# A change to a kernel

A Trainium2 kernel in raw Bass for eight cores. Each change is traced through the code before it is run; then its result is given, and at the end why.

## The inputs

From the reference program:

~~~python
D_MODEL = 2048
BATCH = 4
SEQ = 4096
DEPTH = 1
HEAD_DIM = 64
N_HEADS_SWA = 16
N_KV_SWA = 2
N_HEADS_FOX = 16
WINDOW = 128
BLOCK = 128
D_FF = 5632
CONV_WIDTH = 3
EPS = 1e-6
D_SWA = N_HEADS_SWA * HEAD_DIM
D_KV_SWA = N_KV_SWA * HEAD_DIM
D_FOX = N_HEADS_FOX * HEAD_DIM
D_MIX = D_SWA + D_FOX
D_IN = D_SWA + 2 * D_KV_SWA + 3 * D_FOX + N_HEADS_FOX
def setup_inputs(seed: int = 0) -> dict:
    key = jax.random.key(seed)
    ks = jax.random.split(key, 17)
    f32 = jnp.float32
    nrm = lambda k, shape, s: jax.random.normal(k, shape, f32) * s
    gain = lambda k, n: 1.0 + 0.05 * jax.random.normal(k, (DEPTH, n), f32)
    return {
        "x": jax.random.normal(ks[0], (BATCH, SEQ, D_MODEL), f32),
        "pre_mix_g": gain(ks[1], D_MODEL),
        "w_in": nrm(ks[2], (DEPTH, D_MODEL, D_IN), D_MODEL ** -0.5),
        "b_forget": 2.0 + 0.5 * jax.random.normal(ks[3], (DEPTH, N_HEADS_FOX), f32),
        "sinks": nrm(ks[4], (DEPTH, N_HEADS_SWA), 1.0),
        "grp_swa_g": gain(ks[5], D_SWA),
        "grp_fox_g": gain(ks[6], D_FOX),
        "w_out": nrm(ks[7], (DEPTH, D_MIX, D_MODEL), D_MIX ** -0.5),
        "post_mix_g": gain(ks[8], D_MODEL),
        "pre_ffn_g": gain(ks[9], D_MODEL),
        "w_up": nrm(ks[10], (DEPTH, D_MODEL, 2 * D_FF), D_MODEL ** -0.5),
        "conv_w": nrm(ks[11], (DEPTH, CONV_WIDTH, 2 * D_FF), CONV_WIDTH ** -0.5),
        "conv_b": nrm(ks[12], (DEPTH, 2 * D_FF), 0.02),
        "w_down": nrm(ks[13], (DEPTH, D_FF, D_MODEL), D_FF ** -0.5),
        "post_ffn_g": gain(ks[14], D_MODEL),
    }
~~~

## The kernel

This version passes the check below. Parts that the changes do not touch are left out, as marked.

~~~python
import numpy as np
from contextlib import ExitStack
import concourse.bass as bass
import concourse.mybir as mybir
from concourse.bass_utils import run_bass_kernel_spmd
F32 = mybir.dt.float32
BF16 = mybir.dt.bfloat16
AF = mybir.ActivationFunctionType
ALU = mybir.AluOpType
D = 2048
DIN = 4368
DFF = 5632
NH = 16
HD = 64
EPS = 1e-6
# ... lines 16 to 22 left out
def build_program():
    nc = bass.Bass("TRN2", target_bir_lowering=False)
    def din(name, shape):
        return nc.dram_tensor(name, list(shape), F32, kind="ExternalInput").ap()
    def scratch(name, shape, dt):
        return nc.dram_tensor(name, list(shape), dt, kind="Internal").ap()
# ... lines 29 to 32 left out
    w_out = din("w_out", [4, 128, 16, 512])
# ... lines 34 to 57 left out
    q_d = scratch("q_d", [8, 128, 2, NQ], BF16)
    qa_d = scratch("qa_d", [8, 128, NQ], BF16)
    ka_d = scratch("ka_d", [128, 8, 512], BF16)
    va_d = scratch("va_d", [8, 128, 4, 192], BF16)
# ... lines 62 to 67 stand in the diff
            return root.enter_context(nc.semaphore(name))
        BASE, END = 16512, 229344
        class Place:
            def __init__(self, start, stop):
                self.at, self.stop = start, stop
            def tile(self, name, shape, dt):
                size = (4 if dt == F32 else 2)
                for n in shape[1:]:
                    size *= n
                size = -(-size // 32) * 32
                assert self.at + size <= self.stop, (name, self.at, size, self.stop)
                t = nc.alloc_sbuf_tensor_at(name, list(shape), dt, offset=self.at)
                self.at += size
                return t
        def at(name, shape, dt, offset):
            return nc.alloc_sbuf_tensor_at(name, list(shape), dt, offset=offset)
        const = Place(BASE, END)
        identb = const.tile("identb", [128, 128], BF16)
        tri = const.tile("tri_s", [128, 128], BF16)
        onesb = const.tile("onesb", [128, 16], BF16)
        ggT = const.tile("ggT_s", [128, 16], F32)
        esink = const.tile("esink", [128, 8], F32)
        negb = const.tile("negb", [16, 1], F32)
        flag = const.tile("flag_s", [128, 2], F32)
        hm = const.tile("hm_s", [8, 1], F32)
        hone = const.tile("hone_s", [128, 8], F32)
        cwT = const.tile("cwT_s", [128, 2 * NFC, 3], F32)
        cbT = const.tile("cbT_s", [128, 2 * NFC], F32)
# ... lines 96 to 103 stand in the diff
        p = Place(C1, END)
        hTo = p.tile("hTo", [128, 16, NQ], BF16)
        hTx = p.tile("hTx", [128, 16, 2048], BF16)
        WX = p.at + 2 * 8192
# ... lines 108 to 126 left out
        t3 = p.tile("t3", [128, 3], BF16)
        tf = p.tile("tf", [128, 3], F32)
# ... lines 129 to 163 stand in the diff
        p = Place(X0, END)
        Wo = [p.tile(f"Wo{i}", [128, 16, 512], BF16) for i in range(4)]
        p = Place(A0 + 12320, END)
        mix = [p.tile(f"mix{i}", [128, D], F32) for i in range(4)]
        xs_m = [p.tile(f"xm{i}", [128, D], F32) for i in range(2)]
        h2 = [p.tile(f"h2{i}", [128, D], BF16) for i in range(2)]
# ... lines 170 to 175 stand in the diff
              + [at("Wd10", [128, 4, 512], BF16, X0 + 49216)])
        Wu = [at(f"Wu{i}", [128, 16, 2, 128], BF16, X0 + 16384 + 8192 * i) for i in range(3)]
        yt = [[at(f"yt{i}{j}", [128, 342], F32, X0 + 40960 + 1376 * (2 * i + j)) for j in range(2)] for i in range(3)]
        ev = [[at(f"ev{i}", [128, 512], F32, X0 + 40960 + 2048 * i) for i in range(3)]
# ... lines 180 to 186 left out
        x1l.append(p.tile("x1l1", [128, D], F32))
        ev.append([p.tile(f"ew{i}", [128, 512], F32) for i in range(6)])
        st = ExitStack()
        with st:
            bank = st.enter_context(nc.psum_tensor("bank", [128, 8, 512], F32))
# ... lines 192 to 195 left out
        const_in, constc_in, g_in, wc_in, sp_st, sp_in, fill_st, c_st = (
            sem(n) for n in ("const_in", "constc_in", "g_in", "wc_in", "sp_st", "sp_in", "fill_st", "c_st"))
        x_in = [sem(f"x_in{i}") for i in range(3)]
        w_in_s = [sem(f"w_in{i}") for i in range(3)]
        stg_st = [sem(f"stg_st{i}") for i in range(4)]
        vst_st = [sem(f"vst_st{i}") for i in range(2)]
        pe_tr, pe_mm, act_n, act_tr, act_ev, act_f, dve_n, dve_tr, dve_ev, dve_hb, dve_c = (
            sem(n) for n in ("pe_tr", "pe_mm", "act_n", "act_tr", "act_ev", "act_f", "dve_n", "dve_tr", "dve_ev",
                             "dve_hb", "dve_c"))
        kv_in = [[sem(f"kv_in{i}{j}") for j in range(4)] for i in range(2)]
        q_in = [sem(f"q_in{i}") for i in range(3)]
# ... lines 207 to 214 stand in the diff
        wu_in = [sem(f"wu_in{i}") for i in range(3)]
        wd_in = [sem(f"wd_in{i}") for i in range(11)]
        ev_st = [[sem(f"ev_st{i}") for i in range(5)], [sem(f"ew_st{i}") for i in range(6)]]
        pool_v, dve_neg = sem("pool_v"), sem("dve_neg")
# ... lines 219 to 226 stand in the diff
                             "pool_fin"))
        def end_stage(e, k):
            e.drain().then_inc(stage, 1)
            e.wait_ge(stage, 5 * (k + 1))
        QG = [(0, 412), (412, 412), (824, 412), (1236, 412), (1648, 408)]
# ... lines 232 to 239 left out
        jobs, prog_p = [], []
# ... lines 241 to 263 left out
                    add_job("v", j, t, b0)
        for kind in ("q", "qa"):
# ... lines 266 to 271 stand in the diff
            if j[0] == "v":
                return 4 + j[1]
# ... lines 274 to 279 left out
        def job_engine(n):
            if jobs[n][0] == "f":
                return "act"
            return "act" if n % 2 == 1 and jobs[n][0][0] != "c" else "dve"
# ... lines 284 to 306 left out
        units, unit_job, jobs_a = [], [], []
        last_u = {}
# ... lines 309 to 324 left out
        def job_of(u):
            return ("x" if u[0] == "d" else u[0], u[1], u[2])
        for n, u in enumerate(units):
            last_u[job_of(u)] = n
        aseq = []
# ... lines 330 to 337 left out
        n_v = tally([n for k, n in aseq if k == "V"])
        fin_a = [job_of(units[n]) for k, n in aseq if k == "V" and n == last_u[job_of(units[n])]]
# ... lines 340 to 349 left out
        n_mul = tally([n for n, u in enumerate(units) if u[0] in "wh"])
        last_s = {}
# ... lines 352 to 357 stand in the diff
        H_TILES = [0, 1, 2, 3, 4, 5, 7]
        def block_rows(s):
            return 8 if s == 4 else 128
        def block_place(s):
            n = s if s < 4 else s - 1
            return n // 4, n % 4
        prog_f, pend = [], []
        def emit(atom):
            prog_f.append(atom)
            for item in pend:
                item[0] -= 1
            while pend and min(i[0] for i in pend) <= 0:
                k = min(range(len(pend)), key=lambda q: (pend[q][0], q))
                prog_f.append(pend.pop(k)[1])
        def finish(s, lag_b, lag_t):
# ... lines 373 to 379 stand in the diff
                for nt in range(4):
                    for s in blocks:
                        emit(("op", s, nt))
# ... lines 383 to 416 left out
        prods, f_bank, f_prev, ring = [], {}, {}, 0
        in_bank = [None] * 8
        def use(key, b):
            prods.append(key)
# ... lines 421 to 428 stand in the diff
                for tb in range(8):
# ... lines 430 to 432 left out
        n_pf = tally(prods)
# ... lines 434 to 439 left out
        n_up = tally([a for a in prog_f if a[0] == "up"])
        n_dn = tally([k for k in prods if k[0] == "dn"])
        n_fn = tally([a[1:] for a in prog_f if a[0] == "fin"])
        n_x = tally([s for s in range(17)])
# ... lines 444 to 451 stand in the diff
                e.wait_ge(dve_p, n_op0[key[:3]])
            elif key[0] == "tr" and key[2] == 0:
                e.wait_ge(dve_ft, n_tr[key[1]])
            elif key[0] == "tr":
                e.wait_ge(act_ft, n_tr[key[1]])
            elif key[0] == "up":
                e.wait_ge(dve_y, n_y[key])
            else:
                e.wait_ge(dve_dn, n_dn[key])
# ... lines 461 to 554 left out
        def o_pair(j):
            b = 4 + 2 * obank[j]
            return bank[:, b, :], bank[:, b + 1, :]
# ... lines 558 to 603 left out
        def pe_values(e, n):
# ... lines 605 to 625 left out
            else:
                e.wait_ge(dve_m, n_mul[n])
                for hd, O in enumerate((OA, OB)):
# ... lines 629 to 632 left out
                    for ii in range(4):
                        for k in range(2):
                            c0 = 224 + 4 * ii + 2 * k
                            x = e.matmul(O[:, 8 + 2 * ii:10 + 2 * ii], lhsT=Va[:, ii, k, v], rhs=P[:, hd, c0:c0 + 2],
                                         start=(k == 0), stop=(k == 1))
            x.then_inc(pe_v, 1)
        def pe_a(e):
# ... lines 640 to 674 stand in the diff
                    s = a[1]
                    r = block_rows(s)
                    e.wait_ge(dve_h2, n_b[s])
                    for half in range(2):
                        key = a + (half,)
                        wait_f_evicted(e, f_prev[key])
# ... lines 681 to 685 left out
                elif a[0] == "up":
                    _, ps, fc, g = a
# ... lines 688 to 693 left out
                    for part in range(2):
                        key = a + (part,)
                        wait_f_evicted(e, f_prev[key])
                        B = bank[:, f_bank[key], :]
# ... lines 698 to 742 left out
        def act_p_stage(e):
            act_norm_p(e, 0)
            act_norm_p(e, 1)
            for a in prog_p:
# ... lines 747 to 756 left out
                elif a[0] == "job" and job_engine(a[1]) == "act":
# ... lines 758 to 780 left out
                    else:
# ... lines 782 to 785 left out
                        e.activation(out=stg[s][:, 0:w], in_=B[:, 0:w], func=AF.Copy,
                                     scale=0.125 if j[0][0] == "q" else 1.0).then_inc(act_ev, 1)
        def act_a_stage(e):
# ... lines 789 to 791 left out
            for n, u in enumerate(units):
# ... lines 793 to 797 left out
                if n >= 4:
                    e.wait_ge(pe_v, n_v[n - 4])
                S = s_pair(n)
                if kind in "xd":
                    c0 = b * 128 if kind == "d" else 0
                    e.activation(out=Pt[n % 4][:, :, c0:512], in_=S[:, :, c0:512], func=AF.Exp).then_inc(act_e, 1)
                else:
                    if n_mul[n] >= 2:
                        e.wait_ge(dve_m, n_mul[n] - 1)
                    if kind == "w":
                        e.activation(out=eta[:], in_=S, func=AF.Exp).then_inc(act_e, 1)
# ... lines 809 to 816 stand in the diff
            def gelu(a):
                n = n_up[a] - 1
# ... lines 819 to 829 stand in the diff
                    r = block_rows(s)
                    col = 32 if s == 4 else 2 * (s if s < 4 else s - 1)
                    x = n_x[s] - 1
                    e.wait_ge(pe_f, n_pf[a + (0,)])
                    if nt == 0 and x >= 4:
                        e.wait_ge(dve_h2, n_b[s - 4])
                        e.wait_ge(x1_st[x % 4], 16 * n_x1(s - 4))
                    e.activation(out=mix[x % 4][0:r, nt * 512:(nt + 1) * 512], in_=bank[0:r, f_bank[a + (0,)], :],
                                 func=AF.Identity, scale=rr[0:r, col:col + 1]).then_inc(act_p, 1)
                elif a[0] in ("a", "b"):
# ... lines 840 to 848 left out
                    e.activation(out=junk2[0:r, :], in_=mix[x % 4][0:r, :], func=AF.Square,
                                 accum_out=sth[0:r, k:k + 1])
                    act_root(e, sth[0:r, k:k + 1], sth[0:r, k + 1:k + 2], 1.0 / D, act_q)
                elif a[0] == "tr":
# ... lines 853 to 855 left out
                    T = tbank[:, f_bank[a + (1,)], :, :]
# ... lines 857 to 925 left out
        def dve_p_stage(e):
# ... lines 927 to 929 left out
            for a in prog_p:
# ... lines 931 to 950 left out
                elif a[0] == "ca":
                    e.wait_ge(sp_in, 16)
                    e.wait_ge(pool_z, 1)
                    e.tensor_tensor_scan(out=cs[:], data0=spc[:], data1=zc[:], initial=0.0, op0=ALU.add, op1=ALU.add)
# ... lines 955 to 961 stand in the diff
                    e.wait_ge(pe_mm, n + 1)
                    if j[0] == "c1":
                        e.tensor_copy(out=tf[:], in_=B[:, 0:3]).then_inc(dve_ev, 1)
# ... lines 965 to 979 left out
                    elif j[0] in ("va", "v"):
# ... lines 981 to 986 left out
                        e.tensor_copy(out=vst[s][:].rearrange("p b (k d) -> p b k d", d=64)[:, b0:4, 0:3:2, :],
                                      in_=B[:, b0 * 128:512].rearrange("p (b k d) -> p b k d", k=2, d=64)).then_inc(dve_ev, 1)
                    else:
                        s = (n_stg[n] - 1) % 4
                        if n_stg[n] > 4:
                            e.wait_ge(stg_st[s], stg_dmas[stg_order[n_stg[n] - 5]])
# ... lines 993 to 1033 stand in the diff
            vp = Va[:, :, 0:2, :].rearrange("p s b c -> p s (b c)")
            vx0, vx1 = (vx[:, q, :, :, :].rearrange("p s b c -> p s (b c)") for q in range(2))
            e.tensor_scalar(out=kp, in0=kx[:, 0, :, :], scalar1=flag[:, 0:1], scalar2=None, op0=ALU.mult)
            e.tensor_scalar(out=vp, in0=vx0, scalar1=flag[:, 0:1], scalar2=None, op0=ALU.mult)
            e.drain()
            e.scalar_tensor_tensor(out=kp[:, 1:4, :], in0=kx[:, 1, 1:4, :], scalar=flag[:, 1:2], in1=kp[:, 1:4, :],
                                   op0=ALU.mult, op1=ALU.add)
# ... lines 1041 to 1070 stand in the diff
            def product(a):
                _, ps, fc, g = a
                n = n_up[a] - 1
                e.wait_ge(act_g, n + 1)
                if ps == 0 and fc == 6 and g == 0:
                    for q in range(4):
                        e.wait_ge(x1_st[q], 64)
                    e.wait_ge(act_ft, 17)
                e.drain()
# ... lines 1080 to 1086 stand in the diff
                elif a[0] == "op":
                    _, s, nt = a
                    r = block_rows(s)
                    col = 33 if s == 4 else 2 * (s if s < 4 else s - 1) + 1
                    e.wait_ge(act_p, n_op0[a])
                    e.wait_ge(pe_f, n_pf[a + (1,)])
# ... lines 1093 to 1117 left out
                elif a[0] == "tr":
                    s = a[1]
                    e.wait_ge(pe_f, n_pf[a + (0,)])
                    T = tbank[:, f_bank[a + (0,)], :, :]
# ... lines 1122 to 1208 left out
        def pool_p_stage(e):
# ... lines 1210 to 1215 left out
            for a in prog_p:
# ... lines 1217 to 1219 left out
                elif a[0] == "hb":
                    e.wait_ge(dve_n, NB_P)
# ... lines 1222 to 1227 stand in the diff
                        if n_val % 4 == 0:
                            m, hd = n_val // 8, n_val // 4 % 2
                            e.wait_ge(pe_mm, a[1])
                            for r0, r1_ in ((64, 67), (70, 128)):
# ... lines 1232 to 1240 left out
        def pool_a_stage(e):
            for q in qas + qah:
                e.memset(q[64:128, 0, :], 0.0)
# ... lines 1244 to 1278 stand in the diff
                    e.wait_ge(xm_in[s % 2], 16 * (s // 2 + 1))
                    e.tensor_tensor(out=mix[s % 4][0:r, :], in0=mix[s % 4][0:r, :], in1=xs_m[s % 2][0:r, :],
                                    op=ALU.add).then_inc(pool_x1, 1)
                elif a[0] == "wofree":
                    if a[1] in (1, 2):
                        e.wait_ge(pe_f, n_pf[("op", 16, a[1], 1)])
                    for u in {1: (0, 1), 2: (2,)}.get(a[1], ()):
                        load_up(u)
                elif a[0] == "up":
                    _, ps, fc, g = a
# ... lines 1289 to 1291 left out
                elif a[0] == "wd0":
                    _, ps, k = a
# ... lines 1294 to 1296 left out
                elif a[0] == "dn":
                    _, ps, nt = a
# ... lines 1299 to 1326 left out
        def gpsimd(e):
            e.dma_start(out=identb[:], in_=ident_d[:, :]).then_inc(constc_in, 16)
            e.dma_start(out=Wc[:], in_=wc_d).then_inc(wc_in, 16)
            for dst, src in ((tri, tri_d), (selm, selm_d), (selh, selh_d)):
                e.dma_start(out=dst[:], in_=src[:, :]).then_inc(constc_in, 16)
# ... lines 1332 to 1339 left out
            pool_f_stage(e)
# ... lines 1341 to 1346 stand in the diff
            load_x(1)
            load_x(2)
            for dst, src in ((ggT[:], ggT_d[:, :]), (esink[:], sinkT_d[:, :]), (negb[:], b_forget[:, :]),
                             (flag[:], flag_d[:, :]), (hm[:], hm_d[:, :]), (hone[:], hone_d[:, :]),
                             (cwT[:], cwT_d.rearrange("p (c k) -> p c k", k=3)), (cbT[:], cbT_d[:, :])):
                e.dma_start(out=dst, in_=src).then_inc(const_in, 16)
            e.wait_ge(dve_n, 1)
            load_x(3)
            for a in prog_p:
# ... lines 1356 to 1360 left out
                elif a[0] == "hb":
                    e.wait_ge(sp_st, 16 * 8)
# ... lines 1363 to 1368 stand in the diff
                    if j[0] == "f":
# ... lines 1370 to 1387 left out
                    else:
# ... lines 1389 to 1398 left out
                        else:
# ... lines 1400 to 1403 left out
                            elif j[0] == "qa":
                                c0 = QG[j[2]][0]
                                e.dma_start(out=qa_d[j[1], :, c0:c0 + w], in_=stg[s][:, 0:w]).then_inc(stg_st[s], 16)
                            else:
                                for hd in range(2):
                                    if j[0] == "k":
                                        dst = k_d[j[1], j[2], 0:64, hd, :]
                                    else:
# ... lines 1412 to 1417 stand in the diff
                e.wait_ge(vst_st[s], vst_total[s])
            e.wait_ge(c_st, 16 * n_c)
        def sync_a_stage(e):
            def load_pair(m):
                if m >= 2:
                    e.wait_ge(pe_v, last_v_of_pair[m - 2])
                    e.wait_ge(dve_m, max(n_mul[n] for n in n_mul if units[n][1] == m - 2))
# ... lines 1425 to 1457 left out
            for m in range(8):
# ... lines 1459 to 1465 left out
                    load_pair(m + 1)
# ... lines 1467 to 1472 stand in the diff
                    src = xh_d[:, :]
                else:
                    i, tb = block_place(s)
                    r0 = 2 * i * 512 + tb * 128
                    src = xx[r0:r0 + 128, :]
# ... lines 1478 to 1483 stand in the diff
                if a[0] == "a":
                    s = a[1]
                    e.wait_ge(pool_x1, n_a[s])
                    if s != 4:
                        i, tb = block_place(s)
                        r0 = i * 512 + tb * 128
                        e.dma_start(out=x1_d[r0:r0 + 128, :], in_=mix[s % 4][:]).then_inc(x1_st[s % 4], 16)
                    if s + 2 < 17:
                        load_xm(s + 2)
                elif a[0] in ("dn", "dl"):
# ... lines 1494 to 1497 left out
                    for tb in (range(8) if a[0] == "dn" else [a[1]]):
                        k = n_dn[("dn", ps, nt, tb)] - 1
                        e.wait_ge(dve_dn, k + 1)
                        r0 = ps * 1024 + tb * 128
# ... lines 1502 to 1504 left out
                elif a[0] == "fl":
                    _, ps, tb = a
# ... lines 1507 to 1567 left out
        before = g[2 * i] - 1
# ... lines 1569 to 1595 left out
    w_out = np.asarray(inputs["w_out"], np.float32)[0]
    w_out = np.concatenate([w_out[:1024].reshape(16, 64, D)[swa].reshape(1024, D), w_out[1024:]], axis=0)
# ... lines 1598 to 1608 left out
    al = np.zeros((8, 128, 2, 256), np.float32)
    for m in range(8):
        for hd in range(2):
# ... lines 1612 to 1642 left out
        m["hone"] = np.tile(1.0 - hm.T, (128, 1))
# ... lines 1644 to 1654 left out
~~~

## The check

Each version is built for the chip and then run in the instruction-level simulator with its race detector on. The run must end, and the outputs must be finite and agree with the reference within bounds. A version can fail by a data race, a semaphore race, a deadlock, NaN or inf, wrong values, a read of memory that it has not written, or a refusal by the build. The simulator fills memory that was never written with NaN and refuses most reads of bytes that still belong to an earlier tile.

## Change 1, to the kernel above

~~~diff
--- before.py
+++ after.py
@@ -62,6 +62,7 @@
     sp_d = scratch("sp_d", [16, 4096], F32)
     x1_d = scratch("x1_d", [T_OWN, D], F32)
     y_d = scratch("y_d", [T_OWN, D], F32)
+    wo_d = scratch("wo_d", [4, 128, 16, 512], BF16)
     root = ExitStack()
     with root:
         def sem(name):
@@ -96,8 +97,6 @@
         st3 = const.tile("st3", [128, 24], F32)
         ssd = const.tile("ssd", [128, 64], F32)
         onh = const.tile("onh", [128, 16, 8], BF16)
-        sqh = const.tile("sqh", [128, 16], F32)
-        sqhb = const.tile("sqhb", [128, 16], BF16)
         sth = const.tile("sth", [128, 16], F32)
         rr = const.tile("rr", [128, 34], F32)
         C1 = const.at
@@ -129,35 +128,32 @@
         off = p.tile("off", [128, 1], F32)
         h6 = p.tile("h6", [128, 6], BF16)
         nh6 = p.tile("nh6", [128, 6], BF16)
+        wof = [p.tile(f"wof{i}", [128, 2, 512], F32) for i in range(2)]
+        wob = [p.tile(f"wob{i}", [128, 2, 512], BF16) for i in range(3)]
         p = Place(C1, END)
         on2 = [p.tile(f"on{i}", [128, 16, 1028], BF16) for i in range(2)]
         X0 = p.at
         X1 = X0 + 53312
         A0 = X1
         p = Place(X0, END)
-        Kb = [None, None]
-        Vb = [None, None]
+        Kb, Vb, al, qh, qah = [], [], [], [], []
         for i in range(2):
-            Kb[i] = p.tile(f"Kb{i}", [128, 8, 2, 512], BF16)
-            Vb[i] = p.tile(f"Vb{i}", [128, 32, 192], BF16)
+            if i == 1:
+                p.at = X0 + 32768
+            Kb.append(p.tile(f"Kb{i}", [128, 8, 2, 512], BF16))
+            Vb.append(p.tile(f"Vb{i}", [128, 32, 192], BF16))
+            al.append(p.tile(f"al{i}", [128, 2, 256], F32))
+            qh.append(p.tile(f"qh{i}", [128, 2, 8], BF16))
+            qah.append(p.tile(f"qah{i}", [128, 2, 8], BF16))
         qs = [p.tile(f"qs{i}", [128, 2, 512], BF16) for i in range(3)]
         qas = [p.tile(f"qas{i}", [128, 2, 512], BF16) for i in range(2)]
-        qh = [p.tile(f"qh{i}", [128, 2, 8], BF16) for i in range(2)]
-        qah = [p.tile(f"qah{i}", [128, 2, 8], BF16) for i in range(2)]
-        al = [p.tile(f"al{i}", [128, 2, 256], F32) for i in range(2)]
         Pt = [p.tile(f"Pt{i}", [128, 2, 512], BF16) for i in range(4)]
         Ka = p.tile("Ka", [128, 4, 768], BF16)
         Va = p.tile("Va", [128, 4, 6, 192], BF16)
         eta = p.tile("eta", [128, 2, 512], F32)
-        ocA = p.tile("ocA", [128, 512], F32)
-        ocB = p.tile("ocB", [128, 512], F32)
-        Rt = p.tile("Rt", [128, 512], F32)
-        ot = [p.tile(f"ot{i}", [128, 512], F32) for i in range(2)]
-        sqt = p.tile("sqt", [128, 512], F32)
-        assert p.at <= A0 + 61472
-        p = Place(A0 + 61472, END)
-        sqb = p.tile("sqb", [128, 2, 2048], BF16)
-        sqacc = p.tile("sqacc", [128, 2, 2048], F32)
+        ocA = [p.tile(f"ocA{i}", [128, 512], F32) for i in range(2)]
+        ocB = [p.tile(f"ocB{i}", [128, 512], F32) for i in range(2)]
+        Rt = [p.tile(f"Rt{i}", [128, 512], F32) for i in range(2)]
         p = Place(C1 + 32896, X0)
         kx = p.tile("kx", [128, 2, 4, 256], BF16)
         vx = p.tile("vx", [128, 2, 4, 2, 192], BF16)
@@ -170,6 +166,8 @@
         gpost = p.tile("gpost", [128, D], F32)
         gpre2 = p.tile("gpre2", [128, D], F32)
         junk2 = p.tile("junk2", [128, D], BF16)
+        gj = at("gj", [128, 128], F32, END - 512)
+        assert p.at <= END - 512
         aT = at("aT", [128, NFC, 1026], BF16, A0)
         assert A0 + NFC * 1026 * 2 <= END
         Wd = ([at(f"Wd{i}", [128, 4, 512], BF16, X0 + 4096 * i) for i in range(10)]
@@ -207,8 +205,10 @@
         qa_in = [sem(f"qa_in{i}") for i in range(2)]
         pr_in = [sem(f"pr_in{i}") for i in range(2)]
         sw_in, pool_z, dve_bl = sem("sw_in"), sem("pool_z"), sem("dve_bl")
-        pe_s, pe_v, act_e, act_al, dve_m, dve_oc, dve_o, pool_sq, sq_done = (
-            sem(n) for n in ("pe_s", "pe_v", "act_e", "act_al", "dve_m", "dve_oc", "dve_o", "pool_sq", "sq_done"))
+        pe_s, pe_v, act_e, act_al, dve_m, dve_oc, pool_wo = (
+            sem(n) for n in ("pe_s", "pe_v", "act_e", "act_al", "dve_m", "dve_oc", "pool_wo"))
+        wof_in = [sem(f"wof_in{i}") for i in range(2)]
+        wob_st = [sem(f"wob_st{i}") for i in range(3)]
         wo_in = [sem(f"wo_in{i}") for i in range(4)]
         xm_in = [sem(f"xm_in{i}") for i in range(2)]
         x1_st = [sem(f"x1_st{i}") for i in range(4)]
@@ -219,8 +219,8 @@
         yl_in = [sem(f"yl_in{i}") for i in range(2)]
         x1l_in = [sem(f"x1l_in{i}") for i in range(2)]
         out_st = [sem(f"out_st{i}") for i in range(2)]
-        pe_f, pe_wd, act_r, dve_r, act_p, dve_p, act_q, dve_x1, pool_x1, dve_h2, act_ft, dve_ft = (
-            sem(n) for n in ("pe_f", "pe_wd", "act_r", "dve_r", "act_p", "dve_p", "act_q", "dve_x1", "pool_x1",
+        pe_f, pe_wd, act_r, dve_r, dve_g, act_p, dve_p, act_q, dve_x1, pool_x1, dve_h2, act_ft, dve_ft = (
+            sem(n) for n in ("pe_f", "pe_wd", "act_r", "dve_r", "dve_g", "act_p", "dve_p", "act_q", "dve_x1", "pool_x1",
                              "dve_h2", "act_ft", "dve_ft"))
         act_y, dve_y, act_g, dve_a, dve_dn, act_sq, dve_ss, act_fs, dve_fin, pool_fin = (
             sem(n) for n in ("act_y", "dve_y", "act_g", "dve_a", "dve_dn", "act_sq", "dve_ss", "act_fs", "dve_fin",
@@ -266,6 +266,9 @@
             for m in range(8):
                 for g in range(5):
                     add_job(kind, m, g)
+                    n = (kind == "qa") * 40 + m * 5 + g
+                    if n % 2 == 1 and n // 2 < 32:
+                        prog_p.append(("wo", n // 2))
         def w_index(j):
             if j[0] == "k":
                 return j[1] // 2
@@ -352,6 +355,47 @@
         for n, u in enumerate(units):
             last_s[job_of(u)] = n
         last_v_of_pair = {m: max(n_v[n] for n, u in enumerate(units) if u[1] == m) for m in range(8)}
+        steps = {("V", n): s for s, (k, n) in enumerate(aseq)}
+        now_s, s_at, v_at = 0, {}, {}
+        for k, n in aseq:
+            if k == "S":
+                s_at[n] = now_s
+                now_s += 1
+            else:
+                v_at[n] = now_s
+        ready = [(s_at[n] + 1.7, 0, ("mul", n), 1.3) for n in sorted(n_mul)]
+        parts = []
+        for j in fin_a:
+            t0 = v_at[last_u[j]] + 0.6
+            small = j[0] == "h"
+            parts.append([(t0, ("copy", j), 0.4 if small else 1.4), (t0, ("shift", j), 0.5 if small else 1.0)]
+                         + [(t0, ("recip", j, q), 0.3 if small else 0.8) for q in range(1 if small else 4)]
+                         + [(t0, ("out", j), 0.8 if small else 1.3)])
+        dve_order, clock, k_mul, heads = [], 0.0, 0, 0
+        left = [list(x) for x in parts]
+        copied = 0
+        while k_mul < len(ready) or heads < len(left):
+            pick = []
+            if k_mul < len(ready):
+                pick.append((max(clock, ready[k_mul][0]), 0, "mul"))
+            if copied < len(left) and copied < heads + 2:
+                pick.append((max(clock, left[copied][0][0]), 1, "copy"))
+            if heads < copied:
+                pick.append((max(clock, left[heads][0][0]), 2, "part"))
+            t, _, what = min(pick)
+            if what == "mul":
+                dve_order.append(ready[k_mul][2])
+                clock = t + ready[k_mul][3]
+                k_mul += 1
+            else:
+                q = copied if what == "copy" else heads
+                item = left[q].pop(0)
+                dve_order.append(item[1])
+                clock = t + item[2]
+                if what == "copy":
+                    copied += 1
+                elif not left[q]:
+                    heads += 1
         first_of_pair = {}
         for n, u in enumerate(units):
             first_of_pair.setdefault(u[1], n)
@@ -373,7 +417,9 @@
             prog_f.append(("a", s))
             pend.append([lag_b, ("b", s)])
             pend.append([lag_t, ("tr", s)])
-        emit(("ss",))
+        for s in range(17):
+            emit(("gr", s))
+        prog_f.append(("rr",))
         for tile in range(4):
             blocks = [0, 1, 2, 3] if tile == 0 else [4 * tile + 1 + k for k in range(4)]
             if tile in (0, 3):
@@ -421,8 +467,8 @@
             f_bank[key], f_prev[key] = b, in_bank[b]
             in_bank[b] = key
         for a in prog_f:
-            if a[0] in ("ss", "op", "tr", "up"):
-                for part in range(1 if a[0] == "ss" else 2):
+            if a[0] in ("gr", "op", "tr", "up"):
+                for part in range(1 if a[0] == "gr" else 2):
                     use(a + (part,), ring % 4 * 2 + part)
                 ring += 1
             elif a[0] == "dn":
@@ -444,8 +490,8 @@
         def wait_f_evicted(e, key):
             if key is None:
                 return
-            if key[0] == "ss":
-                e.wait_ge(act_r, 1)
+            if key[0] == "gr":
+                e.wait_ge(dve_g, key[1] + 1)
             elif key[0] == "op" and key[3] == 0:
                 e.wait_ge(act_p, n_op0[key[:3]])
             elif key[0] == "op":
@@ -640,35 +686,34 @@
             e.wait_ge(pool_z, 2)
             for k, n in aseq:
                 pe_scores(e, n) if k == "S" else pe_values(e, n)
+        def block_tokens(s, c):
+            if s == 4:
+                return onh[:, c, :]
+            i, tb = block_place(s)
+            c0 = (i % 2) * 514 + 2 + tb * 128
+            return on2[i // 2][:, c, c0:c0 + 128]
         def pe_f_stage(e):
             for a in prog_f:
-                if a[0] == "ss":
-                    key = ("ss", 0)
-                    e.wait_ge(sq_done, 3)
-                    B = bank[:, f_bank[key], :]
-                    for n in range(16):
-                        for g in range(2):
-                            e.matmul(B[:, 2 * n + g:2 * n + g + 1], lhsT=sqb[:, g, n * 128:(n + 1) * 128],
-                                     rhs=onesb[:, 0:1], start=True, stop=True)
+                if a[0] == "gr":
+                    s = a[1]
+                    r = block_rows(s)
+                    key = a + (0,)
+                    wait_f_evicted(e, f_prev[key])
                     for g in range(2):
-                        x = e.matmul(B[0:8, 32 + g:33 + g], lhsT=sqhb[:, (1 - g) * 8:(2 - g) * 8], rhs=onesb[:, 0:1],
-                                     start=True, stop=True)
+                        for c in range(8 * g, 8 * g + 8):
+                            src = block_tokens(s, c)
+                            x = e.matmul(bank[0:r, f_bank[key], 128 * g:128 * g + r], lhsT=src, rhs=src,
+                                         start=(c % 8 == 0), stop=(c % 8 == 7))
                     x.then_inc(pe_f, 1)
                 elif a[0] == "op":
                     _, s, nt = a
-                    i, tb = block_place(s)
                     e.wait_ge(wo_in[nt], 16)
                     for g in range(2):
                         key = a + (g,)
                         wait_f_evicted(e, f_prev[key])
                         B = bank[:, f_bank[key], :]
                         for c in range(8 * g, 8 * g + 8):
-                            if s == 4:
-                                src = onh[:, c, :]
-                            else:
-                                c0 = (i % 2) * 514 + 2 + tb * 128
-                                src = on2[i // 2][:, c, c0:c0 + 128]
-                            x = e.matmul(B[0:block_rows(s), :], lhsT=src, rhs=Wo[nt][:, c, :],
+                            x = e.matmul(B[0:block_rows(s), :], lhsT=block_tokens(s, c), rhs=Wo[nt][:, c, :],
                                          start=(c % 8 == 0), stop=(c % 8 == 7))
                         x.then_inc(pe_f, 1)
                 elif a[0] == "tr":
@@ -809,8 +854,6 @@
                     else:
                         e.activation(out=Pt[n % 4][:, :, 0:224], in_=S[:, :, 0:224], func=AF.Exp)
                         e.activation(out=eta[:, :, 0:16], in_=S[:, :, 224:240], func=AF.Exp).then_inc(act_e, 1)
-            e.wait_ge(pool_sq, len(fin_a))
-            e.activation(out=sqb[:, 0, :], in_=sqacc[:, 0, :], func=AF.Copy).then_inc(sq_done, 1)
         def act_f_stage(e):
             y_all = [k for k in prog_f if k[0] == "up"]
             q_count = 0
@@ -819,11 +862,10 @@
                 e.wait_ge(dve_y, 2 * n + 2)
                 e.activation(out=yt[n % 3][0][:], in_=yt[n % 3][0][:], func=AF.Gelu_apprx_tanh).then_inc(act_g, 1)
             for a in prog_f:
-                if a[0] == "ss":
-                    e.wait_ge(pe_f, n_pf[("ss", 0)])
-                    B = bank[:, f_bank[("ss", 0)], :]
-                    e.activation(out=rr[:, 0:32], in_=B[:, 0:32], func=AF.Sqrt, scale=1.0 / 1024, bias=EPS)
-                    e.activation(out=rr[0:8, 32:34], in_=B[0:8, 32:34], func=AF.Sqrt, scale=1.0 / 1024, bias=EPS).then_inc(act_r, 1)
+                if a[0] == "rr":
+                    e.wait_ge(dve_g, 17)
+                    e.activation(out=rr[:, 0:32], in_=rr[:, 0:32], func=AF.Sqrt, scale=1.0 / 1024, bias=EPS)
+                    e.activation(out=rr[0:8, 32:34], in_=rr[0:8, 32:34], func=AF.Sqrt, scale=1.0 / 1024, bias=EPS).then_inc(act_r, 1)
                     e.wait_ge(dve_r, 1)
                 elif a[0] == "op":
                     _, s, nt = a
@@ -955,7 +997,7 @@
                     e.drain()
                     dve_split(e, cs[:, 511:512], [t3[:, q:q + 1] for q in range(3)], tf[:, 0:1])
                     e.drain().then_inc(dve_c, 1)
-                elif job_engine(a[1]) == "dve":
+                elif a[0] == "job" and job_engine(a[1]) == "dve":
                     n = a[1]
                     j = jobs[n]
                     B = bank[:, n % 6, :]
@@ -993,41 +1035,41 @@
                         w = job_width(j)
                         e.tensor_scalar(out=stg[s][:, 0:w], in0=B[:, 0:w], scalar1=0.125 if j[0][0] == "q" else 1.0,
                                         scalar2=None, op0=ALU.mult).then_inc(dve_ev, 1)
-        def dve_finalize(e, j):
+        def dve_finalize(e, part, j, q):
             kind, m, i = j
             k = n_fin[j] - 1
             w = 16 if kind == "h" else 512
-            OA, OB = o_pair(j)
-            e.wait_ge(pe_v, n_v[last_u[j]])
+            A, B, R = ocA[k % 2], ocB[k % 2], Rt[k % 2]
             e.drain()
-            e.tensor_copy(out=ocA[:, 0:w], in_=OA[:, 0:w])
-            e.tensor_copy(out=ocB[:, 0:w], in_=OB[:, 0:w]).then_inc(dve_oc, 1)
-            e.drain()
-            for r0, r1_, src in ((0, 64, ocA[64:128, :]), (64, 128, ocB[0:64, :])):
-                if kind == "x":
-                    e.tensor_copy(out=Rt[r0:r1_, 0:w], in_=src[:, 0:w])
-                else:
+            if part == "copy":
+                OA, OB = o_pair(j)
+                e.wait_ge(pe_v, n_v[last_u[j]])
+                e.tensor_copy(out=A[:, 0:w], in_=OA[:, 0:w])
+                e.tensor_copy(out=B[:, 0:w], in_=OB[:, 0:w]).then_inc(dve_oc, 1)
+            elif part == "shift":
+                for r0, r1_, src in ((0, 64, A[64:128, :]), (64, 128, B[0:64, :])):
+                    if kind == "x":
+                        e.tensor_copy(out=R[r0:r1_, 0:w], in_=src[:, 0:w])
+                    else:
+                        if kind == "h":
+                            e.tensor_tensor(out=R[r0:r1_, 0:8], in0=src[:, 0:8], in1=hone[r0:r1_, :], op=ALU.add)
+                        c0 = 8 if kind == "h" else 0
+                        e.tensor_scalar(out=R[r0:r1_, c0:w], in0=src[:, c0:w], scalar1=esink[r0:r1_, m:m + 1], scalar2=None,
+                                        op0=ALU.add)
+            elif part == "recip":
+                c0, c1 = (0, w) if kind == "h" else (q * 128, q * 128 + 128)
+                e.reciprocal(out=R[:, c0:c1], in_=R[:, c0:c1])
+            else:
+                for r0, r1_, src in ((0, 64, A), (64, 128, B)):
                     if kind == "h":
-                        e.tensor_tensor(out=Rt[r0:r1_, 0:8], in0=src[:, 0:8], in1=hone[r0:r1_, :], op=ALU.add)
-                    c0 = 8 if kind == "h" else 0
-                    e.tensor_scalar(out=Rt[r0:r1_, c0:w], in0=src[:, c0:w], scalar1=esink[r0:r1_, m:m + 1], scalar2=None,
-                                    op0=ALU.add)
-            e.drain()
-            e.reciprocal(out=Rt[:, 0:w], in_=Rt[:, 0:w])
-            e.drain()
-            o = ot[k % 2]
-            if k >= 2:
-                e.wait_ge(pool_sq, k - 1)
-            e.tensor_tensor(out=o[0:64, 0:w], in0=ocA[0:64, 0:w], in1=Rt[0:64, 0:w], op=ALU.mult)
-            e.tensor_tensor(out=o[64:128, 0:w], in0=ocB[64:128, 0:w], in1=Rt[64:128, 0:w], op=ALU.mult).then_inc(dve_o, 1)
-            e.drain()
-            if kind == "h":
-                e.tensor_scalar(out=onh[:, 8 + m, :], in0=o[:, 0:8], scalar1=ggT[:, 8 + m:9 + m], scalar2=None, op0=ALU.mult)
-                e.tensor_scalar(out=onh[:, m, :], in0=o[:, 8:16], scalar1=ggT[:, m:m + 1], scalar2=None, op0=ALU.mult)
-            else:
-                c = m + (8 if kind == "x" else 0)
-                c0 = (i % 2) * 514 + 2
-                e.tensor_scalar(out=on2[i // 2][:, c, c0:c0 + 512], in0=o[:], scalar1=ggT[:, c:c + 1], scalar2=None, op0=ALU.mult)
+                        for c, c0 in ((8 + m, 0), (m, 8)):
+                            e.tensor_tensor(out=onh[r0:r1_, c, :], in0=src[r0:r1_, c0:c0 + 8], in1=R[r0:r1_, c0:c0 + 8],
+                                            op=ALU.mult)
+                    else:
+                        c = m + (8 if kind == "x" else 0)
+                        c0 = (i % 2) * 514 + 2
+                        e.tensor_tensor(out=on2[i // 2][r0:r1_, c, c0:c0 + 512], in0=src[r0:r1_, :], in1=R[r0:r1_, :],
+                                        op=ALU.mult)
         def dve_a_stage(e):
             e.wait_ge(sw_in, 16 * 6)
             kp = Ka[:, :, 0:256]
@@ -1041,30 +1083,27 @@
             e.scalar_tensor_tensor(out=vp[:, 1:4, :], in0=vx1[:, 1:4, :], scalar=flag[:, 1:2], in1=vp[:, 1:4, :],
                                    op0=ALU.mult, op1=ALU.add)
             e.drain().then_inc(dve_bl, 1)
-            for k, n in aseq:
+            for item in dve_order:
+                if item[0] != "mul":
+                    dve_finalize(e, item[0], item[1], item[2] if item[0] == "recip" else 0)
+                    continue
+                n = item[1]
                 kind, m, i, t, b = units[n]
-                if k == "S" and kind in "wh":
-                    E = al[m % 2]
-                    e.wait_ge(act_al, m + 2)
-                    e.wait_ge(act_e, n + 1)
-                    P = Pt[n % 4]
+                E = al[m % 2]
+                e.wait_ge(act_al, m + 2)
+                e.wait_ge(act_e, n + 1)
+                P = Pt[n % 4]
+                for hd in range(2):
                     if kind == "w":
-                        for hd in range(2):
-                            x = e.tensor_tensor(out=P[:, hd, :].rearrange("p (q c) -> p q c", c=256),
-                                                in0=eta[:, hd, :].rearrange("p (q c) -> p q c", c=256),
-                                                in1=E[:, hd:hd + 1, :].broadcast_to([128, 2, 256]), op=ALU.mult)
+                        x = e.tensor_tensor(out=P[:, hd, :].rearrange("p (q c) -> p q c", c=256),
+                                            in0=eta[:, hd, :].rearrange("p (q c) -> p q c", c=256),
+                                            in1=E[:, hd:hd + 1, :].broadcast_to([128, 2, 256]), op=ALU.mult)
                     else:
-                        for hd in range(2):
-                            for ii in range(4):
-                                x = e.tensor_tensor(out=P[:, hd, 224 + 4 * ii:228 + 4 * ii].rearrange("p (k t) -> p k t", t=2),
-                                                    in0=eta[:, hd, 4 * ii:4 * ii + 4].rearrange("p (k t) -> p k t", t=2),
-                                                    in1=E[:, hd, :].rearrange("p (k t) -> p k t", t=128)[:, :, 126:128], op=ALU.mult)
-                    x.then_inc(dve_m, 1)
-                elif k == "V" and n == last_u[job_of(units[n])]:
-                    dve_finalize(e, job_of(units[n]))
-            e.wait_ge(pool_sq, len(fin_a))
-            e.tensor_copy(out=sqb[:, 1, :], in_=sqacc[:, 1, :]).then_inc(sq_done, 1)
-            e.tensor_copy(out=sqhb[:], in_=sqh[:]).then_inc(sq_done, 1)
+                        for ii in range(4):
+                            x = e.tensor_tensor(out=P[:, hd, 224 + 4 * ii:228 + 4 * ii].rearrange("p (k t) -> p k t", t=2),
+                                                in0=eta[:, hd, 4 * ii:4 * ii + 4].rearrange("p (k t) -> p k t", t=2),
+                                                in1=E[:, hd, :].rearrange("p (k t) -> p k t", t=128)[:, :, 126:128], op=ALU.mult)
+                x.then_inc(dve_m, 1)
         def dve_f_stage(e):
             y_all = [k for k in prog_f if k[0] == "up"]
             e.wait_ge(g_in, 16 * 3)
@@ -1080,7 +1119,18 @@
                 e.tensor_tensor(out=aT[:, fc, g * 342:g * 342 + 342], in0=yt[n % 3][0][:], in1=yt[n % 3][1][:],
                                 op=ALU.mult).then_inc(dve_a, 1)
             for a in prog_f:
-                if a[0] == "ss":
+                if a[0] == "gr":
+                    s = a[1]
+                    r = block_rows(s)
+                    col = 32 if s == 4 else 2 * (s if s < 4 else s - 1)
+                    e.wait_ge(pe_f, n_pf[a + (0,)])
+                    for g in range(2):
+                        e.drain()
+                        x = e.scalar_tensor_tensor(out=gj[0:r, 0:r], in0=bank[0:r, f_bank[a + (0,)], 128 * g:128 * g + r],
+                                                   scalar=1.0, in1=identb[0:r, 0:r], op0=ALU.mult, op1=ALU.mult,
+                                                   accum_out=rr[0:r, col + g:col + g + 1])
+                    x.then_inc(dve_g, 1)
+                elif a[0] == "rr":
                     e.wait_ge(act_r, 1)
                     e.reciprocal(out=rr[:, 0:32], in_=rr[:, 0:32])
                     e.reciprocal(out=rr[0:8, 32:34], in_=rr[0:8, 32:34]).then_inc(dve_r, 1)
@@ -1222,6 +1272,17 @@
                     e.wait_ge(pe_tr, 2 * NB_P)
                     e.memset(zc[:], 0.0)
                     e.drain().then_inc(pool_z, 1)
+                elif a[0] == "wo":
+                    i = a[1]
+                    e.wait_ge(wof_in[i % 2], 16 * (i // 2 + 1))
+                    if i >= 3:
+                        e.wait_ge(wob_st[i % 3], 16 * (i // 3))
+                    for k in range(2):
+                        c = (i % 8) * 2 + k
+                        x = e.tensor_scalar(out=wob[i % 3][:, k, :], in0=wof[i % 2][:, k, :], scalar1=ggT[:, c:c + 1],
+                                            scalar2=None, op0=ALU.mult)
+                        e.drain()
+                    e.drain().then_inc(pool_wo, 1)
                 elif a[0] == "job":
                     w = w_index(jobs[a[1]])
                     if jobs[a[1]][0] == "v":
@@ -1244,35 +1305,14 @@
                 e.drain()
                 e.memset(q[0:64, 1, :], 0.0)
                 e.drain()
-            e.memset(sqacc[:], 0.0)
-            e.drain()
-            e.memset(sqh[:], 0.0)
             e.drain().then_inc(pool_z, 1)
-            wo0 = False
-            for k, j in enumerate(fin_a):
-                kind, m, i = j
-                o = ot[k % 2]
-                w = 16 if kind == "h" else 512
-                e.wait_ge(dve_o, k + 1)
-                e.tensor_tensor(out=sqt[:, 0:w], in0=o[:, 0:w], in1=o[:, 0:w], op=ALU.mult)
-                e.drain()
-                dst = sqh[:] if kind == "h" else sqacc[:, 1 if kind == "x" else 0, i * 512:(i + 1) * 512]
-                e.tensor_tensor(out=dst, in0=dst, in1=sqt[:, 0:w], op=ALU.add)
-                e.drain().then_inc(pool_sq, 1)
-                if m == 7 and not wo0:
-                    wo0 = True
-                    e.wait_ge(pe_v, last_v_of_pair[6])
-                    e.dma_start(out=Wo[0][:], in_=w_out[0]).then_inc(wo_in[0], 16)
         def pool_f_stage(e):
             def load_up(u):
                 e.dma_start(out=Wu[u % 3][:], in_=w_up[u % NFC]).then_inc(wu_in[u % 3], 16)
             def load_down(p):
                 e.dma_start(out=Wd[wd_slot(p)][:], in_=w_down[p % 44 // 11, p % 11]).then_inc(wd_in[wd_slot(p)], 16)
             for a in prog_f:
-                if a[0] == "ss":
-                    for nt in range(1, 4):
-                        e.dma_start(out=Wo[nt][:], in_=w_out[nt]).then_inc(wo_in[nt], 16)
-                elif a[0] == "a":
+                if a[0] == "a":
                     s = a[1]
                     r = block_rows(s)
                     e.wait_ge(dve_x1, n_a[s])
@@ -1341,6 +1381,10 @@
         def sync_p_stage(e):
             def load_x(b):
                 e.dma_start(out=xs_p[b % 3][:], in_=xx[b * 128:(b + 1) * 128, :]).then_inc(x_in[b % 3], 16)
+            def load_wo(i):
+                e.dma_start(out=wof[i % 2][:], in_=w_out[i // 8, :, (i % 8) * 2:(i % 8) * 2 + 2, :]).then_inc(wof_in[i % 2], 16)
+            def store_wo(i):
+                e.dma_start(out=wo_d[i // 8, :, (i % 8) * 2:(i % 8) * 2 + 2, :], in_=wob[i % 3][:]).then_inc(wob_st[i % 3], 16)
             n_c = 0
             load_x(0)
             e.dma_start(out=gpre[:], in_=g_pre.broadcast_to([128, D])).then_inc(g_in, 16)
@@ -1363,6 +1407,15 @@
                     e.wait_ge(dve_n, NB_P)
                     e.wait_ge(pe_tr, 2 * NB_P)
                     e.dma_start(out=spc[:], in_=sp_d.rearrange("h (t c) -> (h t) c", c=512)).then_inc(sp_in, 16)
+                elif a[0] == "wo":
+                    i = a[1]
+                    if i == 0:
+                        load_wo(0)
+                    else:
+                        e.wait_ge(pool_wo, i)
+                        store_wo(i - 1)
+                    if i + 1 < 32:
+                        load_wo(i + 1)
                 elif a[0] == "job":
                     n = a[1]
                     j = jobs[n]
@@ -1412,6 +1465,10 @@
                                         c0 = QG[j[2]][0]
                                         dst = q_d[j[1], 0:64, hd, c0:c0 + w]
                                     e.dma_start(out=dst, in_=stg[s][hd * 64:(hd + 1) * 64, 0:w]).then_inc(stg_st[s], 16)
+            e.wait_ge(pool_wo, 32)
+            store_wo(31)
+            for s in range(3):
+                e.wait_ge(wob_st[s], 16 * len([i for i in range(32) if i % 3 == s]))
             for s in range(4):
                 e.wait_ge(stg_st[s], stg_total[s])
             for s in range(2):
@@ -1467,6 +1524,10 @@
                 load_qa(4 * m + 2)
                 load_q(4 * m + 3)
                 load_qa(4 * m + 3)
+            e.wait_ge(pe_v, last_v_of_pair[6])
+            e.wait_ge(dve_m, max(n_mul[n] for n in n_mul if units[n][1] == 6))
+            for nt in range(2):
+                e.dma_start(out=Wo[nt][:], in_=wo_d[nt]).then_inc(wo_in[nt], 16)
         def sync_f_stage(e):
             def load_xm(s):
                 if s == 4:
@@ -1478,6 +1539,8 @@
                 e.dma_start(out=xs_m[s % 2][0:block_rows(s), :], in_=src).then_inc(xm_in[s % 2], 16)
             for dst, src in ((gpost, g_post), (gpre2, g_pre2)):
                 e.dma_start(out=dst[:], in_=src.broadcast_to([128, D])).then_inc(g_in, 16)
+            for nt in range(2, 4):
+                e.dma_start(out=Wo[nt][:], in_=wo_d[nt]).then_inc(wo_in[nt], 16)
             load_xm(0)
             load_xm(1)
             for a in prog_f:
~~~

### Trace

1. Hunks in order.
 - `wo_d`: new DRAM scratch, bf16.
 - Constants: `sqh` and `sqhb` go.
 - Stage p: `wof` (2 slots) and `wob` (3 slots) are added.
 - Stage a: each pair's `Kb,Vb,al,qh,qah` are grouped, slot 1 at X0+32768. `ocA,ocB,Rt` get two slots. `ot,sqt,sqb,sqacc` go.
 - Stage f: `gj` at END-512.
 - Semaphores: `pool_wo, wof_in, wob_st, dve_g` come; `dve_o, pool_sq, sq_done` go.
 - `prog_p` gains `wo` atoms. A host model builds `dve_order`. `ss` becomes 17 `gr` atoms and one `rr`.
 - PE computes Gram blocks, DVE takes their diagonals, ACT takes the root in place.
 - `dve_finalize` is cut into parts; the gain moves from `on2` to the weights.
 - Pool scales w_out. Sync loads, stores and later prefetches `Wo`.

2. Space. Constants: 256+256+32+64+32+32+32+32+32+1056+352+96+256+256+64+160 = 3008, so C1 = 19520. X0 = C1+65792 = 85312 and A0 = 138624. `aT` ends at 138624+90288 = 228912, under 229344. Stage a slot 0: 16384+12288+2048+32+32 = 30784, under 32768. Slot 1 ends at X0+63552. Adding 6144+4096+8192+6144+9216+4096+12288 gives X0+113728 = 199040, which fits. Stage f: A0+12320 = 150944, plus 32768+16384+8192+8192+8192+4096 = 228768, against END-512 = 228832. The new assert holds by 64 bytes. Stage p grows by 14336 bytes on top of left-out tiles, so that total cannot be formed.

3. Does `gj` clash with a live tile? It spans 228832 to 229344; `aT` reaches 228912. DVE writes both, `gj` only in the `gr` atoms and `aT` much later. `junk2` ends below it. Closed for the printed tiles.

4. `wo` atoms. n = m*5+g, plus 40 for qa; odd n with n//2 < 32 gives n = 1, 3, ..., 63, hence i = 0..31 once each. Sync at i=0 loads 0 and 1. At i=1 it waits `pool_wo` 1, stores 0 and loads 2 into `wof[0]`, whose reader i=0 is done. At i=17 it waits 17, stores 16 and loads 18. At i=31 it stores 30, and the tail waits 32 and stores 31. Pool waits `wof_in[i%2]` for 16*(i//2+1). Load i+2 is issued only after Pool finished i, so no two loads share a semaphore in flight. For `wob`, i=3 waits `wob_st[0]` 16 (store 0), and i=31 waits `wob_st[1]` 160 (stores 1, 4, ..., 28: ten). Right. Every store is waited for before the stage ends, so later reads of `wo_d` are ordered.

5. Could the loop lock? Sync at atom i waits for Pool's atom i-1. Before that, Pool waits for matmul counts, for `dve_n` and `pe_tr` at `hb`, and for DMAs that sync issued at earlier atoms. No printed wait points forward. The DVE test gained `a[0] == "job"`, without which `job_engine(i)` would have matched `wo` atoms. PE's chain over `prog_p` is left out.

6. Who orders Pool's first read of `ggT`? It arrives on `const_in`, and Pool's opening waits are left out. Sync waits `sp_st` 128 at `hb`; if that atom precedes q and ACT waited for the constants before applying `negb`, `load_wo(0)` and Pool's `wof_in` wait inherit the order. The deciding lines are not printed; nothing printed contradicts it.

7. Gain algebra. Chunk c = (i%8)*2+k of `wo_d` is scaled per partition by `ggT[:, c]`, the factor that `on2[:, c]` used to carry. The norm needs squares without the gain, and the unscaled `on2` now gives them. Halo: `(8+m, 0), (m, 8)` keeps fox in columns 0:8 and swa in 8:16. Group 0 is chunks 0..7, swa, as `(1-g)*8` chose before. Agreement holds.

8. Early `Wo`. `Wo[0:2]` cover X0 to X0+32768, exactly slot 0. Pair 6 is its last tenant, since pair 7 uses slot 1. Sync waits `last_v_of_pair[6]` and pair 6's last `dve_m`, which cover K, V, q and `al`. Pool's memsets of `qah` precede through `pool_z` 2. Both DMA sides are bf16, so the SP queue needs no cast, which the Trainium skill's DMA page allows only from GpSimd. `Wo[2:4]` come after the barrier. Each `wo_in` gets one 16.

9. Gram matmuls. Output is [r, r] at columns 0 and 128 of one bank. Group 0 is closed before group 1's `start`. The PSUM page says `first_mm` clears bits, not data, so group 0 survives. Banks follow ring%4*2: s=0..3 use 0, 2, 4, 6; s=4 returns to 0 and waits `dve_g` 1; s=16 waits `dve_g` 13. The first `op` has ring 17, bank 2, previous key `gr` 13, wait 14. Good.

10. Diagonal on DVE: one PSUM input (`bank`), one SBUF input (`identb`), fp32 output and accumulator. Drains separate the writes of `gj`. Columns 2*block+g, or 32+g on 8 rows, match the later `col` reads. All of `rr[:, 0:32]` is written by sixteen full blocks. ACT waits 17, roots in place and raises `act_r`; DVE waits for it, inverts and raises `dve_r`. No cycle.

11. Finalize slots. `copied < heads + 2` allows copy k+1 while head k is open; they use different k%2. Copy k+2 needs head k's `out` done, on the same queue behind a drain. `shift` crosses halves, `recip` works in 128-column pieces, and `out` reads A and R from the same start partition. The halo add takes `src` at 64 and `hone` at 0, different quadrants, which the VectorE page warns about. Order and operands there are the old ones with a `tensor_scalar` behind; its second read is in `src`'s quadrant, not `hone`'s.

12. Could `dve_order` put a copy before a multiply that its `pe_v` needs? Multiplies are ready at n+1.7, copies at v_at+0.6, and ties go to the multiply. With V at least one score behind, v_at is n+2 or more, so the copy is at n+2.6 or later and comes after the multiply. Only at the tail, v_at = n+1, would the copy read n+1.6 against n+1.7. That needs the last unit to be w or h and an idle modelled clock. The unit order is left out.

13. The opposite: multiplies running ahead while a copy starves and PE waits on `dve_oc`? Each finished x or w job costs 1.4+1.0+3.2+1.3 = 6.9 and each w multiply 1.3. Under backlog the multiply wins and a copy beats a part on ties. A lock needs a backlog longer than the next job on that bank, and long x jobs dilute it. `fin_a`, `obank` and `units` are hidden in part, so this cannot be proved; it remains the main risk.

14. Removed blocks. All printed waits on `pool_sq`, `sq_done` and `dve_o` went with them. `pool_z` is still raised once in stage p and once in stage a, as PE's wait for 2 requires.

15. Weighing. No certain fault was found. The riskiest new access is the `Wo` prefetch over slot 0, closed by `e.wait_ge(pe_v, last_v_of_pair[6])` with the `dve_m` wait. What remains open is a deadlock from the modelled DVE order, then the stage p space. The forecast is a pass.

Verdict before the run: it passes the check (chance of passing: 77 in 100).

### Result

The version passed the check. It also gave the right result on a Trainium2 chip.

## Why change 1 passed

A near version failed with a semaphore race:

~~~text
SemaphoreRace: DVE (I-32837) waits for semaphore $117 stg_st2 >= 576, which can be met by SP (I-39857) (incremented it to 560), SP (I-39858) (incremented it to 576) and also by SP (I-39858) (incremented it to 576), SP (I-39875) (incremented it to 592): on hardware the wait may pass after either.
~~~

From that version to this one:

~~~diff
--- before.py
+++ after.py
@@ -998,5 +998,5 @@
                     dve_split(e, cs[:, 511:512], [t3[:, q:q + 1] for q in range(3)], tf[:, 0:1])
                     e.drain().then_inc(dve_c, 1)
-                elif job_engine(a[1]) == "dve":
+                elif a[0] == "job" and job_engine(a[1]) == "dve":
                     n = a[1]
                     j = jobs[n]
~~~

The place that could most easily have broken is the DVE chain over `prog_p`. Its last branch used to be `elif job_engine(a[1]) == "dve":`. Once `prog_p` holds `("wo", i)` with i from 0 to 31, that test takes i as a job number. Where job i belongs to DVE, the queue runs an eviction a second time: it rewrites that job's destination (a `stg` tile for `ka` and `k`, a `vst` tile for `va`) and raises `dve_ev` again. `a[0] == "job"` keeps those atoms out, so each DVE eviction runs once.

The near version lacks only that guard, and its run stopped at DVE's wait for `stg_st2` >= 576. SP's store taking the semaphore from 560 to 576 meets it, but the one going on to 592 could also be counted. In the intended order the later store to a slot follows the eviction that first waits for the earlier store. Likely the surplus `dve_ev` counts let SP issue that store ahead, or a repeated eviction met a wait placed for another time; SP's waits are left out. A later store is then in flight beside the earlier ones on one semaphore, and the Trainium skill's DMA page says a wait for the earlier count can then pass before the earlier DMA has landed. The rule comes from the message and that page; the guard comes from the code.

The trace in hindsight. The forecast was right. Step 5 decided it: it named the guard `a[0] == "job"` and what `job_engine(i)` would match without it, though not the effect on `dve_ev` and `stg_st`. The pass settles, for this build and simulator, the stage p space of step 2, the `ggT` order of step 6 and the modelled DVE orders of steps 12 and 13. Steps 5, 6, 12 and 13 rested partly on left-out lines. The correct chip result also agrees with step 11's reading of the halo add.

To carry over. When a new kind of atom joins a list that several engines walk, check in every engine's chain that each branch tests the atom's kind before using its number as an index, above all where the branch raises a counter that DMA stores follow.
